# A change to a kernel

A Trainium2 kernel in raw Bass. Each change is traced through the code before it is run; then its result is given, and at the end why.

## The inputs

From the reference program:

~~~python
D_MODEL = 1024
BATCH = 1
SEQ = 512
DEPTH = 1
HEAD_DIM = 64
H_NSA = 4
H_DIL = 6
H_SB = 6
DIL_PAIRS = ((128, 1), (512, 4), (2048, 16))
N_DIL_GROUPS = len(DIL_PAIRS)
H_PER_DIL = H_DIL // N_DIL_GROUPS
CMP_LEN = 32
CMP_STRIDE = 16
CMP_HIDDEN = 128
SEL_BLOCK = 64
SEL_TOPK = 16
WIN_NSA = 512
Q_BLOCK = 128
D_FF = 4 * D_MODEL
N_SOFTMAX_HEADS = H_NSA + H_DIL
RMS_EPS = 1e-6
NEG_INF = -1e30
FORCE_BONUS = 1e4
NSA_Q_W = H_NSA * HEAD_DIM
NSA_KV_W = 6 * HEAD_DIM
NSA_GATE_W = 3 * H_NSA
DIL_W = 3 * H_DIL * HEAD_DIM
SB_W = 3 * H_SB * HEAD_DIM
D_PROJ = NSA_Q_W + NSA_KV_W + NSA_GATE_W + DIL_W + SB_W
PROJ_SPLITS = (NSA_Q_W, NSA_Q_W + NSA_KV_W, NSA_Q_W + NSA_KV_W + NSA_GATE_W,
               NSA_Q_W + NSA_KV_W + NSA_GATE_W + DIL_W)
D_CAT = (H_NSA + H_PER_DIL + H_SB) * HEAD_DIM
DEPTH_2 = 2
CHUNK = 64
N_MIXERS = 2
RWKV_HEAD = 64
RWKV_HEADS = D_MODEL // RWKV_HEAD
DECAY_LORA = 64
AAA_LORA = 64
MV_LORA = 32
GATE_LORA = 160
GN_EPS = 64e-5
CONV_WIDTH = 31
def setup_inputs(seed=0):
    out = dict(first_inputs(seed))
    for name, value in second_inputs(seed + 1).items():
        if name != "x":
            out[name + "_2"] = value
    return out
def setup_inputs(seed=0):
    import zlib
    import numpy as np
    out = dict(_drawn_inputs(seed))
    spreads = {}
    factors = {'norm_mix': 3.493,
     'qk_gain_nsa': 8.0,
     'qk_gain_dil': 8.0,
     'cmp_pe': 2.995,
     'mem_norm_g_2': 8.0,
     'norm_xattn_g_2': 8.0,
     'rwkv_w1_2': 3.434,
     'rwkv_w2_2': 3.43,
     'rwkv_ln_g_2': 3.316,
     'rwkv_ln_b_2': 8.0,
     'conv_b_in_2': 7.59,
     'conv_dw_b_2': 4.285,
     'conv_ln_g_2': 2.875,
     'conv_ln_b_2': 8.0,
     'conv_b_out_2': 5.16}
    for name, (base, spread) in spreads.items():
        noise = np.random.default_rng([zlib.crc32(name.encode()), seed]).standard_normal(out[name].shape)
        drawn = base * np.exp(spread * noise) if base else spread * noise
        out[name] = jnp.asarray(drawn.astype(out[name].dtype))
    for name, factor in factors.items():
        out[name] = (out[name] * factor).astype(out[name].dtype)
    return out
~~~

## The kernel

This version passes the check below. Parts that the changes do not touch are left out, as marked.

~~~python
from contextlib import ExitStack
import numpy as np
import concourse.bass as bass
from concourse import mybir
F32 = mybir.dt.float32
F32R = mybir.dt.float32r
ACT = mybir.ActivationFunctionType
ALU = mybir.AluOpType
AX = mybir.AxisListType
P = 128
T = 512
D = 1024
KD = D // P
HD = 64
NB = T // P
MEM = 256
RING = 4
# ... lines 18 to 21 left out
NEG = -1e30
T_Q, T_CMP, T_KSEL, T_KWIN, T_V, T_DQ, T_DK, T_DV, T_SQ, T_SK, T_SV = 0, 2, 3, 4, 5, 6, 9, 12, 15, 18, 21
N_PROJ = 24
V_TILES = [T_V, T_DV, T_DV + 1, T_DV + 2, T_SV, T_SV + 1, T_SV + 2]
START = 0
F1 = 4096
# ... lines 28 to 34 stand in the diff
             ("cb_in", 16), ("cdw", 8 * TAPS), ("cdw_b", 8), ("cln_g", 8), ("cln_b", 8), ("cb_out", 8),
             ("fdw0", 44 * 3), ("fdw1", 44 * 3), ("gains", 6)]
VEC = {}
_at = 0
for _n, _s in VEC_SIZES:
    VEC[_n] = _at
    _at += _s
N_VEC = _at
HEAD_TILES = 10
WIDE = P
CONST_SIZES = [("ident", 128), ("blockones", 128), ("negtri", 128), ("m4", 512), ("cum", 130), ("eye", 64), ("own", 2 * HEAD_TILES - 2 + WIDE),
# ... lines 46 to 57 left out
        self.sem = nc.alloc_semaphore(name)
# ... lines 59 to 63 left out
        self.sem, self.base = signal.sem, signal.base
    def __call__(self, n):
        return self.base + n
class Arena:
    def __init__(self, k, start):
        self.k, self.at = k, start
    def tile(self, name, *shape, dtype=F32):
        self.k.tiles += 1
        t = self.k.nc.alloc_sbuf_tensor_at(f"{name}_{self.k.tiles}", [P, *shape], dtype, offset=self.at)
        self.at += 4 * int(np.prod(shape))
        return t
    def split(self, name, *shape):
        return Halves(self.tile(f"{name}_hi", *shape, dtype=F32R), self.tile(f"{name}_lo", *shape, dtype=F32R))
# ... lines 77 to 83 left out
    def tile(self, name, shape, dtype):
        self.tiles += 1
        return self.nc.sbuf_tensor(f"{name}_{self.tiles}", shape, dtype)
# ... lines 87 to 92 left out
    def marks(self, *names):
        self.sig(*names)
        out = [Mark(self.signals[n]) for n in names]
        return out if len(out) > 1 else out[0]
    def advance(self, count, *names):
        for n in names:
            self.signals[n].base += count
# ... lines 100 to 115 left out
        self.hi = stack.enter_context(k.tile(f"{name}_hi", [P, *shape], F32R))
        self.lo = stack.enter_context(k.tile(f"{name}_lo", [P, *shape], F32R))
class Halves:
    def __init__(self, hi, lo):
        self.hi, self.lo = hi, lo
def as_float(t):
    return t.bitcast(F32)
class Start:
# ... lines 124 to 131 left out
        self.vecs, self.consts, self.made = k.marks("vecs_landed", "consts_landed", "made")
        self.marks = k.marks("squared", "squares_added", "ahead_hi", "ahead_lo")
        self.free, self.used, self.hi, self.lo = k.sig("bank_free", "chunk_used", "weights_hi", "weights_lo")
        self.hi, self.lo = k.marks("weights_hi", "weights_lo")
# ... lines 136 to 142 left out
    def sync(self, sp):
        k = self.k
        for m in range(KD):
            sp.dma_start(k.x[:, m, :], self.a["x"][:, m, :]).then_inc(self.landed[m].sem, 16)
            if m % 2:
                n = m // 2
                sp.dma_start(k.raw[:, n, :], k.wall[k.first + n]).then_inc(self.slots[n].sem, 16)
    def tensor(self, pe):
        pe.wait_ge(self.made.sem, self.made(2 + len(self.EPS)))
    def scalar(self, act):
        k = self.k
        sq, ac, hi, lo = self.marks
        act.dma_start(k.vecs[:, :], self.a["vecs"]).then_inc(self.vecs.sem, 16)
        act.dma_start(k.consts[:, :], self.a["consts"][:, 0:N_KEEP]).then_inc(self.consts.sem, 16)
        act.wait_ge(self.vecs.sem, self.vecs(16))
        for m in range(KD):
            act.wait_ge(self.landed[m].sem, self.landed[m](16))
            act.activation(self.hs.hi[:, m, :], k.x[:, m, :], ACT.Copy, scale=k.vec("norm_mix", m)).then_inc(hi.sem, 1)
# ... lines 161 to 163 left out
            if m in (1, 3):
                n = m // 2
                act.wait_ge(self.slots[n].sem, self.slots[n](16))
                act.activation(k.w.hi[:, n, :], k.raw[:, n, :], ACT.Copy).then_inc(self.hi.sem, 1)
        act.wait_ge(self.consts.sem, self.consts(16))
        act.wait_ge(self.made.sem, self.made(2 + len(self.EPS)))
    def vector(self, v):
        k = self.k
        sq, ac, hi, lo = self.marks
# ... lines 173 to 178 left out
        v.wait_ge(self.vecs.sem, self.vecs(16))
        def rest(m):
            v.wait_ge(hi.sem, hi(m + 1))
            v.scalar_tensor_tensor(self.hs.lo[:, m, :], k.x[:, m, :], k.vec("norm_mix", m), as_float(self.hs.hi[:, m, :]),
                                   ALU.mult, ALU.subtract).then_inc(lo.sem, 1)
# ... lines 184 to 192 left out
        sq, ac, hi, lo = self.marks
# ... lines 194 to 201 left out
def open_ring(k, arena, n_chunks):
    rests = Arena(k, arena.at)
    k.raw, k.w = arena.tile("raw", RING, 1024), Halves(arena.tile("w_hi", RING, 1024, dtype=F32R), None)
    k.w.lo = rests.tile("w_lo", RING, 1024, dtype=F32R)
# ... lines 206 to 226 left out
class Linear:
    def __init__(self, k, m_tiles, kt, src, act=None, vector=None, pool=None, width=T, feed=None, unroll=False,
                 norm=False, bank=0, ready=None, prev=None, fill=None, release=False, middle=None, packed=False, held=0, early=0):
        self.held, self.early = held, early
        self.k, self.kt, self.src, self.act, self.evict, self.pool = k, kt, src, act, vector, pool
        self.width, self.feed, self.norm, self.bank, self.ready, self.unroll = width, feed, norm, bank, ready, unroll
        self.prev, self.fill, self.middle = prev, fill, middle
# ... lines 234 to 237 left out
        self.marks = k.marks("chunk_used", "bank_free", "weights_hi", "weights_lo", "fed")
# ... lines 239 to 247 left out
        self.raw, self.w, self.slots = k.raw, k.w, k.slots()
# ... lines 249 to 251 left out
        self.summed = k.marks("tile_summed")
# ... lines 253 to 258 left out
    def sync(self, sp):
        used, free, hi_r, lo_r, fed = self.marks
        lead = self.lead
        def load(i, j):
# ... lines 263 to 270 left out
            sp.dma_start(self.raw[:, s, :], source).then_inc(self.slots[s].sem, 16)
# ... lines 272 to 277 left out
    def tensor(self, pe):
        k, src, kt, per, width = self.k, self.src, self.kt, self.per, self.width
        used, free, hi_r, lo_r, fed = self.marks
        summed, root, inverse, added = self.norm_marks
# ... lines 282 to 304 left out
        for i in range(self.n_groups) if by_tile else passes(
# ... lines 306 to 320 left out
            for j in range(4):
# ... lines 322 to 339 left out
                if self.norm and first_group and j == 0:
                    pe.wait_ge(added.sem, added(0))
                    pe.matmul(k.ps[:, other, :], k.ones[:, :], k.squares[:, :], start=True, stop=True
                              ).then_inc(summed.sem, 1)
    def through(self, m):
        return self.kt + self.early if self.early and m == 0 else (m + 1) * self.kt
    def packed_tile(self, pe, m, out, first, last):
        kt, src, width, early = self.kt, self.src, self.width, self.early
        used, lo_r = self.marks[0], self.marks[3]
        for q in range(first, last):
# ... lines 350 to 364 left out
            elif q == kt - 1:
                mm.then_inc(self.summed.sem, 1)
    def split_hi(self, e, i, n):
        used, free, hi_r, lo_r, fed = self.marks
# ... lines 369 to 372 left out
        e.activation(self.w.hi[:, s, :], self.raw[:, s, :], ACT.Copy).then_inc(hi_r.sem, 1)
    def split_lo(self, e, i, n):
        used, free, hi_r, lo_r, fed = self.marks
# ... lines 376 to 380 left out
    def wait_summed(self, e, m):
        used, through = self.marks[0], self.through(m)
        if through % 8 == 0:
            e.wait_ge(used.sem, used(through // 8))
        else:
            e.wait_ge(self.summed.sem, self.summed(sum(1 for t in range(m + 1) if self.through(t) % 8)))
# ... lines 387 to 398 left out
    def scalar(self, e):
        k, per = self.k, self.per
        used, free, hi_r, lo_r, fed = self.marks
        summed, root, inverse, added = self.norm_marks
# ... lines 403 to 409 left out
        if self.norm:
            self.split_step(0, 0, step)
            self.split_step(0, 1, step)
            e.wait_ge(summed.sem, summed(1))
# ... lines 414 to 427 left out
        used, free, hi_r, lo_r, fed = self.marks
# ... lines 429 to 445 left out
    def vector(self, e):
        k = self.k
        summed, root, inverse, added = self.norm_marks
# ... lines 449 to 458 left out
def run(k, *stages):
    with k.nc.Block() as block:
        @block.sync
        def _(sp):
# ... lines 463 to 465 left out
        def _(pe):
# ... lines 467 to 469 left out
        def _(act):
# ... lines 471 to 473 left out
        def _(g):
# ... lines 475 to 477 left out
        def _(v):
# ... lines 479 to 486 left out
def copy_out(k, out, scale=1.0, width=T):
    used, free = k.marks("chunk_used", "bank_free")
    def act(e, i, j):
        e.wait_ge(used.sem, used(i * 4 + (j + 1)))
        e.activation(dyn(out, i * 4 + j)[:, 0:width], k.ps[:, j, 0:width], ACT.Copy, scale=scale).then_inc(free.sem, 1)
    return act
class ClosingTile:
# ... lines 494 to 521 left out
    def sums(self, pe, h):
        product, added, squared, summed, root, inverse, spread = self.closing
# ... lines 524 to 527 left out
        mm.then_inc(summed.sem, 1)
    def spreads(self, pe, h):
        k, (product, added, squared, summed, root, inverse, spread) = self.k, self.closing
# ... lines 531 to 534 left out
    def tile(self, pe):
        k, last = self.k, self.last
        pe.wait_ge(last.evicted.sem, last.evicted(KD - 4 + RING))
        self.side(pe, 0, {})
        pe.wait_ge(last.added.sem, last.added(KD - 1))
        for b in range(4):
            pe.matmul(k.ps[:, 4 + b, 0:1], k.squares[:, b * P:(b + 1) * P], k.ones[:, 0:1], start=True, stop=False)
        pe.wait_ge(last.evicted.sem, last.evicted(KD - 1 + RING))
        self.side(pe, 1, {4: lambda pe: self.sums(pe, 0), 8: lambda pe: self.spreads(pe, 0)})
        self.sums(pe, 1)
        self.spreads(pe, 1)
    def squares(self, act):
        k, (product, added, squared, summed, root, inverse, spread) = self.k, self.closing
        act.wait_ge(self.last.added.sem, self.last.added(KD - 2))
        for h in range(2):
            act.wait_ge(added.sem, added(h + 1))
            act.activation(self.last.squared[:, 1, self.SIDES[h]], k.x[:, KD - 1, self.SIDES[h]], ACT.Square).then_inc(squared.sem, 1)
            act.wait_ge(summed.sem, summed(h + 1))
# ... lines 553 to 576 left out
def residual(k, kt, src, tmp, per=1, bias=None, squares=True, gain=None, feed=None, early=None, bank=0, ready=None, prev=None,
             packed=False, fill=None, closing=False, interleaved=0):
    used, free, sq, ac = k.marks("chunk_used", "bank_free", "squared", "squares_added")
    hi_r, lo_r = k.marks("ahead_hi", "ahead_lo")
    sqt, ahead = tmp.squared, k.ahead
    def rest(e, m):
        e.wait_ge(hi_r.sem, hi_r(m + 1))
        e.scalar_tensor_tensor(ahead.lo[:, m, :], k.x[:, m, :], k.vec(gain, m), as_float(ahead.hi[:, m, :]), ALU.mult,
                               ALU.subtract).then_inc(lo_r.sem, 1)
# ... lines 586 to 604 left out
    def act(e, i, j):
# ... lines 606 to 616 left out
        e.activation(ahead.hi[:, m, :], k.x[:, m, :], ACT.Copy, scale=k.vec(gain, m)).then_inc(hi_r.sem, 1)
# ... lines 618 to 638 left out
class Heads:
# ... lines 640 to 646 left out
    def __init__(self, k, a, pj, start, kc, vc, top, pr_at):
# ... lines 648 to 661 left out
        self.raw = start.sq[:, :, :].rearrange("p a t -> p (a t)")[:, 0:32 * N_CMP].rearrange("p (j n) -> p j n", n=N_CMP)
# ... lines 663 to 667 left out
        self.rt, self.stacked = roots.tile("hn_rt", T), roots.tile("hn_hi", T, dtype=F32R)
# ... lines 669 to 693 left out
        at = self.pr[:, self.TILES[n][0], :].rearrange("p (b t) -> p b t", b=NB)
# ... lines 695 to 699 left out
        for half in range(2):
# ... lines 701 to 777 left out
    def keys(self, v):
# ... lines 779 to 809 left out
    def turn(self, pe, i):
# ... lines 811 to 819 left out
    def turned(self, act, i):
# ... lines 821 to 823 left out
class Projection:
# ... lines 825 to 830 left out
    def __init__(self, k, a, st, pr, vt, gates, cat, hs, pieces):
# ... lines 832 to 834 left out
        self.sp, self.at, self.gw, self.valid = tile("sb_sp", 1280), tile("sb_at", 1280), tile("gates_w", KD, 12), \
            tile("valid", 1)
        self.parts, self.negs = Split(st, k, "sb_parts", 1280), st.enter_context(k.tile("negs", [P, 2, P], F32R))
        self.used, self.free, self.inverse = k.marks("chunk_used", "bank_free", "inverse")
# ... lines 839 to 848 left out
    def linear(self, hs, ready):
        return Linear(self.k, N_PROJ, KD, hs, act=self.in_scalar, vector=self.in_vector, pool=self.in_pool,
                      fill=self.in_tensor, unroll=True, norm=True, ready=ready, middle=self.amid)
# ... lines 852 to 857 left out
    def in_tensor(self, pe, t):
# ... lines 859 to 863 left out
        h, part = self.step(t)
# ... lines 865 to 899 left out
        h, part = self.step(t)
# ... lines 901 to 925 left out
        h, part = self.step(t)
# ... lines 927 to 963 left out
        h, part = self.step(4 * i + j)
# ... lines 965 to 979 left out
    def turn(self, pe, i):
# ... lines 981 to 984 left out
    def turned(self, act, i):
# ... lines 986 to 1031 left out
        for n, part in enumerate((self.parts.hi, self.parts.lo)):
# ... lines 1033 to 1110 left out
class Softmax:
    NM, L, W, E, NMM, EL = range(6)
# ... lines 1113 to 1124 left out
        free = Arena(k, start.hs_at)
# ... lines 1126 to 1131 left out
        self.part = Linear(k, KD, 3, Halves(pj.cat.hi[:, 3:6, :], pj.cat.lo[:, 3:6, :]), packed=True, unroll=True)
# ... lines 1133 to 1147 left out
    def at(self, qb, u):
        if qb:
            return self.k.ps[:, (qb * self.U + u) % 4, 0:self.width(u, qb)]
        bank, c = (1, 2, 0, 3, 1, 2)[u // 8 * 2 + u % 2], u % 8 // 2 * P
        return self.k.ps[:, bank, c:c + self.width(u, qb)]
    def sync(self, sp):
        self.part.sync(sp)
    def tensor(self, pe):
        k, pr, vt, kc, vc, units = self.k, self.pr, self.vt, self.kc, self.vc, self.units
        U, part, probs, width, between, pt = self.U, self.part, self.probs, self.width, self.between, self.pt
        added, projected = self.part.marks[1], self.pj.free
        sc, bi, scaled, scaled_v, tr = k.sig("scores", "biased", "scaled_by_pool", "scaled_by_vector", "transposed")
# ... lines 1160 to 1164 left out
        def scores(qb, u):
            g = qb * U + u
            qt, half, key = units[u][:3]
# ... lines 1168 to 1180 left out
            keys = kc[o:o + 64, 0:w_] if key is None else pr[o:o + 64, key, 0:w_]
            pe.matmul(self.at(qb, u), pr[o:o + 64, qt, qb * P:(qb + 1) * P], keys,
                      start=True, stop=True).then_inc(sc.sem, 1)
        def turn(qb, u):
# ... lines 1185 to 1243 left out
        U, part, probs, stats, width, between = self.U, self.part, self.probs, self.stats, self.width, self.between
        added, NM = self.part.marks[1], self.NM
        sc, bi, ex, wt, scaled = k.sig("scores", "biased", "exps", "weights", "scaled_by_pool")
        scaled_v, tr, oh, oe, sm = k.sig("scaled_by_vector", "transposed", "mixer_out_hi", "mixer_out", "small_steps")
# ... lines 1248 to 1312 left out
    def scalar(self, act):
        k, cat, units, U, part, probs = self.k, self.cat, self.units, self.U, self.part, self.probs
        stats, width, pt, NM, L, E = self.stats, self.width, self.pt, self.NM, self.L, self.E
        NMM = self.NMM
        bi, ex, tr, pt_r, pv = k.sig("biased", "exps", "transposed", "transposed_out", "pv_done")
# ... lines 1318 to 1323 left out
        def merged(qb):
            act.wait_ge(sm.sem, sm(5 * qb + 1))
            for j in range(2):
                act.activation(stats(qb, E)[:, j:6:2], stats(qb, NM)[:, 12 + j:18:2], ACT.Exp,
                               scale=-1.0, bias=stats(qb, NMM)[:, j:j + 1]).then_inc(mg.sem, 1)
# ... lines 1329 to 1360 left out
    def gpsimd(self, gp):
        k, U, part, probs, stats, W = self.k, self.U, self.part, self.probs, self.stats, self.W
# ... lines 1363 to 1381 left out
def first_block(k, a):
    nc = k.nc
    with ExitStack() as outer:
# ... lines 1385 to 1410 left out
        room = Arena(k, low + 128 * 1024)
        tmp = Scratch(room.tile("sqr", 2, T))
        with nc.Block() as block:
            @block.vector
            def _(v):
# ... lines 1416 to 1424 left out
def mlp(k, room, hid, tmp, ready, early):
    half = F1 // P // 2
# ... lines 1427 to 1429 left out
        used, free, whole_r, hi, lo = k.marks("chunk_used", "bank_free", "hidden_whole", "hidden_hi", "hidden_lo")
        def act(e, i, j, free=free, hi=hi):
# ... lines 1432 to 1445 left out
        stages.append(Linear(k, half, KD, k.ahead, act=act, vector=vector, norm=(n == 0), bank=4, prev=KD,
                             ready=ready if n == 0 else None))
# ... lines 1448 to 1450 left out
        stages.append(residual(k, half, hid, tmp, per=2, squares=(n == 1), ready=made, prev=half, early=early if n else None))
    return stages
class Feed:
    def __init__(self, rec, i, whole, before=None):
        self.k, self.rec, self.i, self.whole, self.before = rec.k, rec, i, whole, before
        self.n = whole.shape[1]
        self.marks = rec.k.marks("mix_based", "mix_made", "fed_hi", "fed")
# ... lines 1458 to 1460 left out
        based, made, hi, fed = self.marks
# ... lines 1462 to 1467 left out
        based, made, hi, fed = self.marks
# ... lines 1469 to 1473 left out
        based, made, hi, fed = self.marks
# ... lines 1475 to 1479 left out
        based, made, hi, fed = self.marks
# ... lines 1481 to 1483 left out
class MixInputs:
# ... lines 1485 to 1488 left out
        self.marks = k.marks("summed", "root", "inverse", "squares_added")
# ... lines 1490 to 1494 left out
    def tensor(self, pe):
        k, rec = self.k, self.rec
        summed, root, inverse, added = self.marks
# ... lines 1498 to 1509 left out
    def scalar(self, act):
        k, rec = self.k, self.rec
        summed, root, inverse, added = self.marks
# ... lines 1513 to 1539 left out
    def vector(self, v):
        k, rec = self.k, self.rec
        summed, root, inverse, added = self.marks
# ... lines 1543 to 1579 left out
class Recurrence:
    C = 8
    L = 64
    ORDER = (0, 4, 1, 5, 2, 6, 3, 7)
    def __init__(self, k, a, low):
        self.k, self.a = k, a
        at = lambda kb: Arena(k, low + 1024 * kb)
# ... lines 1587 to 1597 left out
        self.inner_a, self.rt = Arena(k, k.root_at).tile("inner_a", T, dtype=F32R), Arena(k, k.root_at).tile("kk_rt", T)
# ... lines 1599 to 1604 left out
        s.at = rates.at
# ... lines 1606 to 1618 left out
        self.W, self.Q, self.S = late.tile("W", NB, 2, 64), late.tile("Q", NB, 2, 64), late.tile("S", self.C, 64)
        self.turned = (self.q1, self.q2), (late.tile("blocks4", 32, 32), late.tile("blocks5", 32, 32))
# ... lines 1621 to 1637 left out
    def half(self, hh):
# ... lines 1639 to 1648 left out
    def build(self):
        k = self.k
        used, self.free = k.marks("chunk_used", "bank_free")
# ... lines 1652 to 1654 left out
        keys = Linear(k, KD, KD, self.xs, act=self.keys_scalar, vector=self.keys_vector, ready=self.feed_k.handed,
                      fill=self.keys_tensor, release=True, unroll=True)
# ... lines 1657 to 1662 left out
        values = Linear(k, KD, KD, self.xs, act=self.values_scalar, vector=self.values_vector, middle=self.values_middle, ready=self.feed_v.handed,
                        fill=self.values_tensor, unroll=True)
# ... lines 1665 to 1689 left out
    def keys_tensor(self, pe, t):
        k, wait, done = self.k, self.wait, self.done
# ... lines 1692 to 1711 left out
    def keys_scalar(self, act, i, j):
        k, wait, done = self.k, self.wait, self.done
# ... lines 1714 to 1719 left out
        act.activation(self.sq[:, t % 2, :], k.ps[:, j, :], ACT.Square, scale=k.vec("k_k", t)).then_inc(self.k_free.sem, 1)
# ... lines 1721 to 1779 left out
        k, wait, done = self.k, self.wait, self.done
# ... lines 1781 to 1788 left out
        k, wait, done = self.k, self.wait, self.done
# ... lines 1790 to 1802 left out
        wait, done = self.wait, self.done
# ... lines 1804 to 1807 left out
        wait, done = self.wait, self.done
# ... lines 1809 to 1829 left out
        k, wait, done = self.k, self.wait, self.done
# ... lines 1831 to 1843 left out
        wait, done = self.wait, self.done
# ... lines 1845 to 1865 left out
    def values_tensor(self, pe, t):
# ... lines 1867 to 1873 left out
        k, wait = self.k, self.wait
# ... lines 1875 to 1887 left out
        at = slice(8 * (p % 4), 8 * (p % 4) + 8)
# ... lines 1889 to 1898 left out
        k, wait, done = self.k, self.wait, self.done
# ... lines 1900 to 1915 left out
    def solve_steps(self, v, batch):
        wait, done = self.wait, self.done
# ... lines 1918 to 1941 left out
        turned, straight = self.turned[batch]
# ... lines 1943 to 1945 left out
    def place(self, g, p):
        wait, done = self.wait, self.done
# ... lines 1948 to 1952 left out
        turned, straight = self.turned[p // 4]
        at = slice(8 * (p % 4), 8 * (p % 4) + 8)
# ... lines 1955 to 1961 left out
        k, wait, done = self.k, self.wait, self.done
# ... lines 1963 to 2301 left out
class GroupNorm:
# ... lines 2303 to 2326 left out
    def sync(self, sp):
# ... lines 2328 to 2331 left out
        for n in range(2):
            sp.dma_start(k.raw[:, n, :], k.wall[k.first + n]).then_inc(self.slots[n].sem, 16)
        sp.dma_start(self.wb[:, :, :], a["lora_b"][:, 2:4, :]).then_inc(ld.sem, 16)
        for n in range(2, k.lead):
            if n >= RING:
                sp.wait_ge(lo_r.sem, lo_r(n - RING + 1))
            sp.dma_start(k.raw[:, n % RING, :], k.wall[k.first + n]).then_inc(self.slots[n % RING].sem, 16)
# ... lines 2339 to 2349 left out
    def tensor(self, pe):
        k, y = self.k, self.y
        me, ce, sq, va, rt, iv, sp_r, go, n1, n2, nd, zh, zl = self.marks
        squared, summed, root, inverse, normed, hi, fed = self.memory
# ... lines 2354 to 2368 left out
        pe.matmul(k.ps[:, 4, 0:MEM], k.ones[:, :], self.sqm[:, 0, :], start=True, stop=True).then_inc(summed.sem, 1)
    def fill(self, pe, t):
# ... lines 2371 to 2379 left out
    def scalar(self, act):
        k, y = self.k, self.y
        me, ce, sq, va, rt, iv, sp_r, go, n1, n2, nd, zh, zl = self.marks
        squared, summed, root, inverse, normed, hi, fed = self.memory
# ... lines 2384 to 2391 left out
        def split(n):
            act.wait_ge(self.slots[n].sem, self.slots[n].base + 16)
            act.activation(k.w.hi[:, n, :], k.raw[:, n, :], ACT.Copy).then_inc(hi_r.sem, 1)
# ... lines 2395 to 2404 left out
        act.wait_ge(summed.sem, summed(1))
        act.activation(k.root[:, 0:MEM], k.ps[:, 4, 0:MEM], ACT.Sqrt, scale=1.0 / D, bias=k.bias[1e-6]).then_inc(root.sem, 1)
        act.wait_ge(va.sem, va(KD))
        act.activation(self.rtt[:, :], k.ps[:, 2, :], ACT.Sqrt, scale=1.0 / 64, bias=k.bias[64e-5]).then_inc(rt.sem, 1)
# ... lines 2409 to 2420 left out
    def gpsimd(self, g):
# ... lines 2422 to 2428 left out
        for n in range(AHEAD):
            g.wait_ge(hi_r.sem, hi_r(n + 1))
            g.tensor_tensor(k.w.lo[:, n, :], k.raw[:, n, :], as_float(k.w.hi[:, n, :]), ALU.subtract).then_inc(lo_r.sem, 1)
# ... lines 2432 to 2434 left out
        g.tensor_tensor(self.gw_lo[:, :], self.wb[:, 0, :], as_float(self.gw_hi[:, :]), ALU.subtract).then_inc(low.sem, 1)
    def vector(self, v):
        k, y = self.k, self.y
        whole, low, rounded, remainder = self.gains
        me, ce, sq, va, rt, iv, sp_r, go, n1, n2, nd, zh, zl = self.marks
        squared, summed, root, inverse, normed, hi, fed = self.memory
# ... lines 2441 to 2457 left out
        v.wait_ge(rt.sem, rt(1))
# ... lines 2459 to 2461 left out
        v.tensor_tensor(self.gw_rest[64:96, :], self.wb[64:96, 1, :], as_float(self.gw_rest[64:96, :]), ALU.subtract
                        ).then_inc(low.sem, 1)
        v.wait_ge(rounded.sem, rounded(1))
        v.tensor_tensor(self.rows[64:P, :], self.rtt[64:P, :], as_float(self.rows[64:P, :]), ALU.subtract).then_inc(remainder.sem, 1)
# ... lines 2466 to 2473 left out
        def rest(m):
            v.wait_ge(zh.sem, zh(m + 1))
            v.tensor_tensor(self.z.lo[:, m, :], y[:, m, :], as_float(self.z.hi[:, m, :]), ALU.subtract).then_inc(zl.sem, 1)
# ... lines 2477 to 2485 left out
class MemoryKeys:
    def __init__(self, k, km, vt, turned):
        self.k, self.km, self.vt, self.raw = k, km, vt, turned
        self.used, self.free, self.tr, self.te = k.marks("chunk_used", "bank_free", "transposed", "transposed_out")
        k.advance(4, "transposed", "transposed_out")
    def taken(self, act, bank, m):
        act.wait_ge(self.used.sem, self.used(m + 1))
# ... lines 2493 to 2506 stand in the diff
        for n in range(4):
            act.wait_ge(self.tr.sem, self.tr(n + 1))
            act.activation(self.vt[:, n % 2, (n // 2) * 512:(n // 2) * 512 + 512], self.k.ps[:, 4 + n, :], ACT.Copy
                           ).then_inc(self.te.sem, 1)
class Attention:
    U = 16
    def __init__(self, k, km, vt, at):
# ... lines 2514 to 2516 left out
        self.out = Halves(at(0).tile("os_hi", KD, T, dtype=F32R), at(64).tile("os_lo", KD, T, dtype=F32R))
# ... lines 2518 to 2522 left out
    def queries(self, ready):
# ... lines 2524 to 2533 left out
        return Linear(k, KD, KD, k.ahead, vector=vector, act=act, fill=self.tensor_step, norm=True, bank=4, unroll=True,
# ... lines 2535 to 2543 left out
    def tensor_step(self, pe, t):
        k = self.k
        sc, mx, ex, rc, wt, tr, te, po, oh, oe = self.marks
# ... lines 2547 to 2557 left out
        if n is not None:
# ... lines 2559 to 2565 left out
            mm.then_inc(tr.sem, 1)
# ... lines 2567 to 2578 left out
    def vector_step(self, v, t):
        k, st = self.k, self.st
        sc, mx, ex, rc, wt, tr, te, po, oh, oe = self.marks
# ... lines 2582 to 2590 left out
        if n is not None:
            v.wait_ge(oh.sem, oh(n + 1))
            v.tensor_tensor(self.out.lo[:, n, :], k.ps[:, self.out_bank(n), :], as_float(self.out.hi[:, n, :]), ALU.subtract
                            ).then_inc(oe.sem, 1)
    def scalar_step(self, act, t):
        k, st = self.k, self.st
        sc, mx, ex, rc, wt, tr, te, po, oh, oe = self.marks
        for u in self.units(t):
            act.wait_ge(mx.sem, mx(u + 1))
            if u >= 4:
                act.wait_ge(tr.sem, tr(u // 2 - 1))
# ... lines 2602 to 2604 left out
        if n is not None:
            h, qb = n // 2, 2 * (n % 2)
            act.wait_ge(tr.sem, tr(n + 1))
# ... lines 2608 to 2621 left out
            self.tensor_step(pe, t)
    def vector(self, v):
        for t in range(KD, 13):
            self.vector_step(v, t)
    def scalar(self, act):
        for t in range(KD, 13):
# ... lines 2628 to 2644 stand in the diff
        self.linear = Linear(k, 2 * KD, KD, k.ahead, act=self.inputs_scalar, vector=self.inputs_vector, pool=self.inputs_pool,
# ... lines 2646 to 2652 stand in the diff
    def memory(self, keys, ms):
        self.keys = keys
        return Linear(self.k, 2 * KD, KD, ms, act=self.memory_scalar, vector=self.memory_vector, fill=self.memory_tensor,
                      width=MEM, bank=4, prev=0, unroll=True)
# ... lines 2657 to 2668 stand in the diff
            return
        f = 2 * i + j // 2
        v.wait_ge(self.scaled.sem, self.scaled(2 * f + 1))
        v.wait_ge(self.sig_r.sem, self.sig_r(f + 1))
        v.scalar_tensor_tensor(u[:, f, TAPS - 1:], k.ps[:, 4 + j - 1, :], k.vec("cb_in", f), sg[:, f % 2, :],
                               ALU.add, ALU.mult).then_inc(self.free.sem, 2)
        self.taps_vector(v, self.BOUNDS[f], self.BOUNDS[f + 1])
    def taps_vector(self, v, first, last):
        k = self.k
        for pair, n in (divmod(at, self.PAIR_OPS) for at in range(first, last)):
            base = pair * self.PAIR_OPS
            m, t = 2 * pair + n % 2, PE_TAPS + n // 2
            bank = k.ps[:, m % 4, :]
            if n < 2:
                v.wait_ge(self.summed.sem, self.summed(m + 1))
            else:
                v.wait_ge(self.added.sem, self.added(base + n - 1))
            v.scalar_tensor_tensor(bank, self.u[:, m, t:t + T], self.tap(m, t), bank, ALU.mult, ALU.add
# ... lines 2687 to 2707 stand in the diff
        act.wait_ge(self.scaled.sem, self.scaled(2 * f + 2))
        if f >= 2:
# ... lines 2710 to 2721 stand in the diff
            act.activation(self.y[:, m, :], self.k.ps[:, m % 4, :], ACT.Identity, bias=self.k.vec("cdw_b", m)
                           ).then_inc(self.kept.sem, 1)
    def mean_tensor(self, pe, m):
        pe.wait_ge(self.kept.sem, self.kept(max(m, 4) + 1))
        mm = pe.matmul(self.k.ps[:, 0, :], self.k.ones[:, :], self.y[:, m, :], start=(m == 0), stop=(m == KD - 1))
# ... lines 2727 to 2729 left out
        sq = self.norm[2]
        pe.wait_ge(sq.sem, sq(m + 1))
        mm = pe.matmul(self.k.ps[:, 1, :], self.k.ones[:, :], self.sq[:, m, :], start=(m == 0), stop=(m == KD - 1))
        if m == KD - 1:
            mm.then_inc(self.norm[3].sem, 1)
# ... lines 2735 to 2744 stand in the diff
        k, y = self.k, self.y
        me, ce, sq, va, rt, iv, n1, n2, hi, fed = self.norm
        self.taps_vector(v, self.BOUNDS[KD], 4 * self.PAIR_OPS)
        v.wait_ge(me.sem, me(1))
        for m in range(KD):
            v.scalar_tensor_tensor(y[:, m, :], k.ps[:, 0, :], -1.0 / D, y[:, m, :], ALU.mult, ALU.add).then_inc(ce.sem, 1)
        v.wait_ge(rt.sem, rt(1))
        v.reciprocal(k.ps[:, 2, :], self.rt[:, :]).then_inc(iv.sem, 1)
        v.wait_ge(iv.sem, iv(1))
        def rest(m):
            v.wait_ge(hi.sem, hi(m + 1))
            v.tensor_tensor(self.out.lo[:, m, :], y[:, m, :], as_float(self.out.hi[:, m, :]), ALU.subtract
# ... lines 2757 to 2764 left out
    def memory_scalar(self, act, i, j):
        k, y, m = self.k, self.y, 4 * i + j
        me, ce, sq, va, rt, iv, n1, n2, hi, fed = self.norm
        self.keys.taken(act, 4, m)
# ... lines 2769 to 2774 left out
        if m == 14:
            act.wait_ge(va.sem, va(1))
            act.activation(self.rt[:, :], k.ps[:, 1, :], ACT.Sqrt, scale=1.0 / D, bias=k.bias[1e-5]).then_inc(rt.sem, 1)
# ... lines 2778 to 2783 left out
def conv_ffn(k, layer, at, tmp, ready, gain=None, closing=False):
    w0 = VEC[f"fdw{layer}"]
    a_ = Halves(at(64).tile("ffn_a_hi", FFN_PARTS[0], T, dtype=F32R), at(0).tile("ffn_a_lo", FFN_PARTS[0], T, dtype=F32R))
    room = at(88)
    sg, tm, ub = room.tile("ffn_s", 2, T), room.tile("ffn_t", 2, T), at(48).tile("ffn_u", 4, T + 2)
    padz = k.marks("zeroed")
# ... lines 2790 to 2792 left out
    for part, FT in enumerate(FFN_PARTS):
# ... lines 2794 to 2802 left out
        def vector(e, i, j, used=used, free=free, ub_r=ub_r, cv=cv, silu=silu, hi=hi, lo=lo, before=before):
# ... lines 2804 to 2811 left out
            for t in (2, 1, 0):
                for jj in range(2):
# ... lines 2814 to 2820 left out
                    else:
                        if before == 0 and m < 2 and t == 1:
                            e.wait_ge(padz.sem, padz(1))
# ... lines 2824 to 2829 left out
            e.tensor_tensor(a_.lo[:, f, :], tm[:, f % 2, :], as_float(a_.hi[:, f, :]), ALU.subtract).then_inc(lo.sem, 1)
        def pool(e, i, j, used=used):
            if i == 0 and j == 0:
                e.wait_ge(used.sem, used(1))
                e.memset(ub[:, :, 0:2], 0.0).then_inc(padz.sem, 1)
# ... lines 2835 to 2881 left out
def second_block(k, a, recurrence, result):
    nc = k.nc
    low, top = k.low, nc.sbuf_usable_end // 64 * 64 - 4 * 2 * KD * T
    at = lambda kb: Arena(k, low + 1024 * kb)
    assert low + 144 * 1024 <= top
    ring = at(96)
    k.raw, k.w = ring.tile("raw", RING, 1024), ring.split("w", RING, 1024)
    k.lead, k.first, k.limit = RING + AHEAD, k.chunk, k.n_chunks
    room = Arena(k, low + 151 * 1024)
    k.ahead = Arena(k, top).split("ahead", KD, T)
# ... lines 2892 to 2894 left out
    turned = Arena(k, top + 24 * 1024).tile("kv_turned", KD, MEM)
    z = Halves(at(0).tile("z_hi", KD, T, dtype=F32R), at(80).tile("z_lo", KD, T, dtype=F32R))
    gn = GroupNorm(k, a, recurrence, z, at(24).tile("mem", KD, MEM), at(16).tile("sqm", KD, MEM), ms, room, at(56))
    assert room.at <= top + 24 * 1024
    keys = MemoryKeys(k, km, vt, turned)
    def keys_scalar(act, i, j):
        m = 4 * i + j
        keys.taken(act, 0, m)
        if 2 <= m <= KD + 1:
            gn.rounded(act, m - 2)
    kv = Linear(k, 2 * KD, KD, ms, act=keys_scalar, width=MEM, ready=gn.fed, fill=gn.fill, unroll=True)
    out = residual(k, KD, z, tmp, gain="xattn0", ready=gn.handed, prev=0, fill=keys.turn, early=keys.turned)
    stages = [gn, kv, out]
    for layer in range(2):
# ... lines 2909 to 2911 left out
        ffn = conv_ffn(k, layer, at, tmp, os_.handed, gain="mix1" if layer == 0 else None,
                       closing=(layer == 1))
        stages += [q, attention, os_, *ffn]
        if layer:
            break
        conformer = Conformer(k, at, top, ffn[-1].handed, KD)
# ... lines 2918 to 2924 stand in the diff
def build(nc, a, out):
    k = Core(nc)
    k.wall = a["wall"]
    k.n_chunks = a["wall"].shape[0]
    k.x = nc.alloc_sbuf_tensor("x_stream", [P, KD, T], F32)
# ... lines 2930 to 2932 left out
    k.root = nc.alloc_sbuf_tensor("root", [P, T], F32)
    assert k.root_at == k.squares_at + 4 * T and nc.sbuf_base == k.root_at + 4 * T
    k.vecs = nc.alloc_sbuf_tensor("vecs", [P, N_VEC], F32)
# ... lines 2936 to 2940 left out
    k.ident = k.cst("ident", 128)
# ... lines 2942 to 2944 left out
    with ExitStack() as ring:
        ring.enter_context(k.tile("fence", [P, 2 * RING * 1024 + 16], F32))
        open_ring(k, Arena(k, k.low), N_PROJ + 6 + 64 + 3 * KD)
# ... lines 2948 to 2950 left out
def chunks(w):
    K, M = w.shape
    per = -(-K // 1024)
    full = np.zeros((per * 1024, M), w.dtype)
    full[:K] = w
    return np.ascontiguousarray(full.reshape(per, 8, P, M // P, P).transpose(3, 0, 2, 1, 4)).reshape(-1, P, 1024)
def stream(w, early=0):
    K, M = w.shape
    tiles = w.reshape(K // P, P, M // P, P).transpose(2, 0, 1, 3)
    if early:
        first = np.concatenate([tiles[0, :early], tiles[1, :early], tiles[0, early:], tiles[1, early:]])
# ... lines 2962 to 2967 left out
def layout(i):
# ... lines 2969 to 2988 left out
    vecs = {"norm_mix": col(n["norm_mix"][0]), "norm_mlp": col(n["norm_mlp"][0]), "mem_norm": col(n["mem_norm_g_2"]),
# ... lines 2990 to 3018 left out
def constants():
# ... lines 3020 to 3037 left out
    m, half = np.arange(2 * HEAD_TILES)[None] // 2, np.arange(2 * HEAD_TILES)[None] % 2
# ... lines 3039 to 3061 left out
~~~

## The check

Each version is built for the chip and then run in the instruction-level simulator with its race detector on. The run must end, and the outputs must be finite and agree with the reference within bounds. A version can fail by a data race, a semaphore race, a deadlock, NaN or inf, wrong values, a read of memory that it has not written, or a refusal by the build. The simulator fills memory that was never written with NaN and refuses most reads of bytes that still belong to an earlier tile.

## Change 1, to the kernel above

~~~diff
--- before.py
+++ after.py
@@ -28,7 +28,7 @@
 F2 = 2816
 FFN_PARTS = (12, 10)
 TAPS = 31
-PE_TAPS = 7
+PE_TAPS = 9
 VEC_SIZES = [("norm_mix", 8), ("norm_mlp", 8), ("mem_norm", 8), ("mix0", 8), ("mix1", 8),
              ("xattn0", 8), ("xattn1", 8), ("ffn0", 8), ("ffn1", 8), ("final", 8), ("mu", 48),
              ("w0", 8), ("a0", 8), ("k_k", 8), ("k_a", 8), ("r_k", 8), ("ln_g", 8), ("ln_b", 8),
@@ -2493,14 +2493,18 @@
         out = self.km[:, m, :] if m < KD else self.raw[:, m - KD, :]
         act.activation(out, self.k.ps[:, bank + m % 4, 0:MEM], ACT.Copy).then_inc(self.free.sem, 1)
     def turn(self, pe, t):
+        if t == 0:
+            self.turns(pe)
+        self.kept(pe, t)
+    def turns(self, pe):
         k = self.k
-        if t == 0:
-            pe.wait_ge(self.free.sem, self.free(2 * KD + RING))
-            for n in range(4):
-                mb, half = n % 2, n // 2
-                for q in range(4):
-                    mm = pe.transpose(k.ps[:, 4 + n, q * P:(q + 1) * P], self.raw[:, 4 * half + q, mb * P:(mb + 1) * P], k.ident)
+        pe.wait_ge(self.free.sem, self.free(2 * KD + RING))
+        for n in range(4):
+            mb, half = n % 2, n // 2
+            for q in range(4):
+                mm = pe.transpose(k.ps[:, 4 + n, q * P:(q + 1) * P], self.raw[:, 4 * half + q, mb * P:(mb + 1) * P], k.ident)
                 mm.then_inc(self.tr.sem, 1)
+    def kept(self, pe, t):
         if t == KD - 1:
             pe.wait_ge(self.te.sem, self.te(4))
     def turned(self, act):
@@ -2628,17 +2632,25 @@
             self.scalar_step(act, t)
 class Conformer:
     PAIR_OPS = 2 * (TAPS - PE_TAPS)
-    BOUNDS = (0, 0, 12, 34, 48, 70, 96, 118, 140)
+    BOUNDS = (0, 0, 11, 31, 44, 64, 88, 108, 128)
     def __init__(self, k, at, top, ready, prev):
         self.k = k
         room = at(17)
         self.u, self.sg = at(0).tile("conv_u", KD, T + TAPS - 1), room.tile("conv_s", 2, T)
-        self.rt, self.y, self.diag = room.tile("ln_rt", T), at(64).tile("conv_y", KD, T), at(80).tile("conv_dg", 4, PE_TAPS, P)
+        self.rt, self.y = room.tile("ln_rt", T), at(64).tile("conv_y", KD, T)
+        self.taps_hi, self.taps_lo = room.tile("taps_hi", KD, PE_TAPS, dtype=F32R), room.tile("taps_lo", KD, PE_TAPS)
+        diagonals, window, early_keys = at(80), at(56), Arena(k, at(56).at - 4 * PE_TAPS * P)
+        self.diag_hi = [diagonals.tile("conv_dg_hi", PE_TAPS, P, dtype=F32R) for _ in range(2)]
+        self.diag_lo = [a.tile("conv_dg_lo", PE_TAPS, P, dtype=F32R) for a in (diagonals, early_keys)]
+        self.W = T + PE_TAPS - 1
+        self.u_hi = [window.tile("conv_u_hi", self.W, dtype=F32R) for _ in range(2)]
+        self.u_lo = [a.tile("conv_u_lo", self.W, dtype=F32R) for a in (window, at(28))]
         self.sq = Arena(k, top).tile("ln_sq", KD, T)
         self.out = Halves(at(0).tile("ys_hi", KD, T, dtype=F32R), at(80).tile("ys_lo", KD, T, dtype=F32R))
         self.used, self.free, self.sig_r, self.scaled = k.marks("chunk_used", "bank_free", "sigmoid_made", "normed_sums")
         self.dg, self.padz, self.summed, self.added, self.kept = k.marks("diagonals", "zeroed", "taps_summed", "taps_added",
                                                                          "conv_taken")
+        self.parts, self.u_hi_r, self.u_lo_r = k.marks("tap_parts", "conv_u_hi", "conv_u_lo")
         self.norm = k.marks("gn_mean", "gn_centred", "gn_squared", "gn_var", "gn_root", "gn_inverse", "gn_scaled",
                             "gn_shifted", "fed_hi", "fed")
         self.handed = self.norm[9]
@@ -2646,7 +2658,9 @@
                              fill=self.inputs_tensor, unroll=True, norm=True, bank=4, ready=ready, prev=prev)
         k.advance(KD, "sigmoid_made", "taps_summed", "conv_taken")
         k.advance(2 * KD, "normed_sums")
-        k.advance(KD * PE_TAPS, "diagonals")
+        k.advance(2 * KD * PE_TAPS, "diagonals")
+        k.advance(2, "tap_parts")
+        k.advance(KD, "conv_u_hi", "conv_u_lo")
         k.advance(1, "zeroed", "gn_mean", "gn_var", "gn_root", "gn_inverse")
         k.advance(KD * (TAPS - PE_TAPS), "taps_added")
         k.advance(KD, "gn_centred", "gn_squared", "gn_scaled", "gn_shifted", "fed_hi", "fed")
@@ -2657,12 +2671,26 @@
     def tap(self, m, t):
         c = VEC["cdw"] + TAPS * m + t
         return self.k.vecs[:, c:c + 1]
+    def taps(self):
+        c = VEC["cdw"]
+        return self.k.vecs[:, c:c + KD * TAPS].rearrange("p (m t) -> p m t", t=TAPS)[:, :, 0:PE_TAPS]
     def inputs_pool(self, g, i, j):
         if i == 0 and j == 0:
             g.wait_ge(self.used.sem, self.used(1))
             g.memset(self.u[:, :, 0:TAPS - 1], 0.0).then_inc(self.padz.sem, 1)
+        if j % 2:
+            f = 2 * i + j // 2
+            g.wait_ge(self.u_hi_r.sem, self.u_hi_r(f + 1))
+            if f >= 2:
+                g.wait_ge(self.summed.sem, self.summed(f - 1))
+            g.tensor_tensor(self.u_lo[f % 2][:, :], self.u[:, f, 0:self.W], as_float(self.u_hi[f % 2][:, :]), ALU.subtract
+                            ).then_inc(self.u_lo_r.sem, 1)
     def inputs_vector(self, v, i, j):
         k, u, sg = self.k, self.u, self.sg
+        if i == 0 and j == 0:
+            v.wait_ge(self.parts.sem, self.parts(1))
+            v.tensor_tensor(self.taps_lo[:, :, :], self.taps(), as_float(self.taps_hi[:, :, :]), ALU.subtract
+                            ).then_inc(self.parts.sem, 1)
         v.wait_ge(self.used.sem, self.used(4 * i + j + 1))
         v.tensor_tensor(k.ps[:, 4 + j, :], k.ps[:, 4 + j, :], k.root[:, :], ALU.mult).then_inc(self.scaled.sem, 1)
         if j % 2 == 0:
@@ -2687,21 +2715,25 @@
                                    ).then_inc(self.added.sem, 1)
     def taps_tensor(self, pe, m):
         k = self.k
-        if m == 0:
-            pe.wait_ge(self.padz.sem, self.padz(1))
-        pe.wait_ge(self.free.sem, self.free(2 * m + 2 + RING))
-        pe.wait_ge(self.dg.sem, self.dg(PE_TAPS * (m + 1)))
+        pe.wait_ge(self.u_hi_r.sem, self.u_hi_r(m + 1))
+        pe.wait_ge(self.u_lo_r.sem, self.u_lo_r(m + 1))
+        pe.wait_ge(self.dg.sem, self.dg(2 * PE_TAPS * (m + 1)))
         if m >= 4:
             pe.wait_ge(self.kept.sem, self.kept(m - 3))
+        hi, lo, u_hi, u_lo = self.diag_hi[m % 2], self.diag_lo[m % 2], self.u_hi[m % 2], self.u_lo[m % 2]
         for t in range(PE_TAPS):
-            mm = pe.matmul(k.ps[:, m % 4, :], self.diag[:, m % 4, t, :], self.u[:, m, t:t + T], start=(t == 0),
-                           stop=(t == PE_TAPS - 1))
+            pe.matmul(k.ps[:, m % 4, :], hi[:, t, :], u_hi[:, t:t + T], start=(t == 0), stop=False)
+            pe.matmul(k.ps[:, m % 4, :], hi[:, t, :], u_lo[:, t:t + T], start=False, stop=False)
+            mm = pe.matmul(k.ps[:, m % 4, :], lo[:, t, :], u_hi[:, t:t + T], start=False, stop=(t == PE_TAPS - 1))
         mm.then_inc(self.summed.sem, 1)
     def inputs_tensor(self, pe, t):
         for m in {3: (0,), 4: (1,), 6: (2,), 8: (3,), 10: (4,), 12: (5,), 14: (6,)}.get(t, ()):
             self.taps_tensor(pe, m)
     def inputs_scalar(self, act, i, j):
         k = self.k
+        if i == 0 and j == 0:
+            act.activation(self.taps_hi[:, :, :], self.taps(), ACT.Copy).then_inc(self.parts.sem, 1)
+            self.diagonal(act, 0)
         if j % 2 == 0:
             return
         f = 2 * i + j // 2
@@ -2710,12 +2742,24 @@
             act.wait_ge(self.free.sem, self.free(2 * (f - 1) + RING))
         act.activation(self.sg[:, f % 2, :], k.ps[:, 4 + j, :], ACT.Sigmoid, bias=k.vec("cb_in", 8 + f)
                        ).then_inc(self.sig_r.sem, 1)
-        if f >= 4:
-            act.wait_ge(self.summed.sem, self.summed(f - 3))
-        for t in range(PE_TAPS):
-            act.activation(self.diag[:, f % 4, t, :], k.ident, ACT.Copy, scale=self.tap(f, t)).then_inc(self.dg.sem, 1)
+        if f == 0:
+            act.wait_ge(self.padz.sem, self.padz(1))
+        act.wait_ge(self.free.sem, self.free(2 * f + 2 + RING))
+        if f >= 2:
+            act.wait_ge(self.summed.sem, self.summed(f - 1))
+        act.activation(self.u_hi[f % 2][:, :], self.u[:, f, 0:self.W], ACT.Copy).then_inc(self.u_hi_r.sem, 1)
         if f in (4, 6):
             self.keep(act, f // 2 - 2)
+        if f + 1 < KD:
+            self.diagonal(act, f + 1)
+    def diagonal(self, act, m):
+        if m == 0:
+            act.wait_ge(self.parts.sem, self.parts(2))
+        if m >= 2:
+            act.wait_ge(self.summed.sem, self.summed(m - 1))
+        for out, part in ((self.diag_hi[m % 2], as_float(self.taps_hi)), (self.diag_lo[m % 2], self.taps_lo)):
+            for t in range(PE_TAPS):
+                act.activation(out[:, t, :], self.k.ident, ACT.Copy, scale=part[:, m, t:t + 1]).then_inc(self.dg.sem, 1)
     def keep(self, act, pair):
         act.wait_ge(self.added.sem, self.added(self.PAIR_OPS * (pair + 1)))
         for m in (2 * pair, 2 * pair + 1):
@@ -2735,10 +2779,12 @@
     def memory_tensor(self, pe, t):
         if t == 0:
             self.taps_tensor(pe, KD - 1)
-        for m in {6: (0, 1, 2), 7: (3, 4, 5), 11: (6, 7)}.get(t, ()):
+        for m in {6: (0, 1, 2), 7: (3, 4, 5), 12: (6, 7)}.get(t, ()):
             self.mean_tensor(pe, m)
-        for m in {13: (0, 1, 2, 3), 14: (4, 5, 6, 7)}.get(t, ()):
+        for m in {14: range(KD)}.get(t, ()):
             self.variance_tensor(pe, m)
+        if t == 2 * KD - 1:
+            self.keys.turns(pe)
     def memory_vector(self, v, i, j):
         if i or j:
             return
@@ -2918,7 +2964,7 @@
         again = MemoryKeys(k, km, vt, turned)
         kv = conformer.memory(again, ms)
         out = residual(k, KD, conformer.out, tmp, bias="cb_out", gain="xattn1", ready=conformer.handed, prev=2 * KD,
-                       fill=again.turn, early=again.turned)
+                       fill=again.kept, early=again.turned)
         stages += [conformer.linear, kv, out]
     run(k, *stages, FinalNorm(k, ffn[-1], result))
     close_ring(k)
~~~

### Trace

1. The diff in order.
 - PE_TAPS 7 to 9.
 - `turn` splits into `turns` (transposes, banks 4 to 7) and `kept`.
 - BOUNDS are new; `taps_hi`/`taps_lo`, two-slot `diag_hi`/`diag_lo`, `u_hi`/`u_lo` and semaphores `tap_parts`, `conv_u_hi`, `conv_u_lo` appear.
 - The advance counts change to match.
 - `inputs_pool` makes `u_lo`; `inputs_vector` makes `taps_lo`.
 - `taps_tensor` issues three F32R products per tap and drops its padz and free waits.
 - `inputs_scalar` makes `taps_hi`, `u_hi` and the diagonals.
 - `memory_tensor` moves mean (6,7) to t=12, all variance to t=14, and adds turns at t=15.
 - The residual's fill becomes `again.kept`.

2. Addresses, in bytes after low. `u` is 8·542·4 = 17344, under 17408. `sg` 4096 and `rt` 2048 end at 23552; the two tap tables add 288 each, ending at 24128. `u_lo[1]` occupies 28672 to 30752. `diag_lo[1]` occupies 52736 to 57344. `u_hi` pair and `u_lo[0]` run 57344 to 63584, under `y` at 65536. Diagonals run 81920 to 95744, under the ring at 98304. The new tiles do not overlap one another. The allocation of `km`, `vt` and `ms` is on left-out lines; `early_keys` names its region as keys, but this cannot be proved here.

3. Do early act writes meet the FFN's old bytes? `diagonal(act, 0)` runs at step (0,0), before any `used` wait of its own. FFN `a_.hi` spans 65536 to 90112 and was read by the last residual's matmuls. The linear has norm=True, and its scalar does `e.wait_ge(summed.sem, summed(1))` before its steps. That count comes from the PE product over `k.squares`, behind the earlier matmuls; the Trainium skill (TensorE) states that matmuls start and complete in program order. The reads are finished. `ffn_u` ends 32 bytes into `u_hi[0]`, which is written only after `free(2 * f + 2 + RING)`, so that closes too.

4. Tap parts: act writes `taps_hi` and increments to 1; vector waits `parts(1)`, writes `taps_lo`, increments to 2; act waits `parts(2)` before reading both. Can another increment meet parts(1)? Vector's own comes only after it, so no. Act's same-engine read of `taps_hi` is covered by that round trip.

5. Counts. Diagonals: 9 hi and 9 lo, so 18 per m, matching `2 * PE_TAPS * (m + 1)` and the advance of 144. PAIR_OPS is 44, four pairs 176, and `taps_added` advances by 8·22 = 176. BOUNDS ends at 128; `memory_vector` covers 128 to 176.

6. Window data: W = 520 covers the last slice, 8:520. For f=0, act waits padz(1), then free(2+RING), which vector raises by 2 after writing u[0]; then it writes `u_hi[0]`. Pool waits u_hi_r(1) and writes `u_lo[0]`. PE waits both parts plus dg(18). The removed padz and free waits hold through act. Vector's later taps wait `summed(m+1)`, which follows from the same chain, so its reads of the pad and of its own u are ordered.

7. Slot reuse. At f=2 act and pool both wait summed(1), which ends taps 0. `diagonal(act, 2)`, called at f=1, waits summed(1) too. At f=7 the wait is summed(6). Every two-slot overwrite is preceded by completion of its reader.

8. Does the deeper chain cycle? Act f=1 finishes with diagonal 2, needing taps 0 (t=3); those need diagonal 0, `u_hi` 0 and `u_lo` 0, all earlier. Act f=3 (tile 7) needs summed(3), taps 2 at t=6, whose inputs come from f=2. Act f=6 (tile 13) needs summed(6), taps 5 at t=12, whose `u_hi` comes from f=5. Vector f=1 waits summed(2), taps 1 at t=4, needing act f=1's `u_hi`, which needs only the free increment vector issued before its taps. No cycle appears in the printed lines. The pool's weight remainders interleave on left-out lines.

9. Bank reuse: taps 4 at t=10 needs kept(1). Act keeps pair 0 at f=4 after added(44), and BOUNDS[4] = 44 is reached at vector f=3. Taps 6 at t=14 needs kept(3), kept at f=6 after added(88); BOUNDS[6] = 88 is reached at f=5. Pair 2 starts at f=6 with summed(5), from t=10. The banks turn over in time.

10. The last taps, m=7, run at memory t=0 and read `diag_lo[1]`. If `km` starts at 48 KiB, its tile 3 is the first to overlap, and act writes that after used(4), later in PE order than taps 7. `vt` is written only after `tr`, later still.

11. Norm movement: mean (6,7) at t=12 waits kept(8); variance at t=14 waits sq(8); act at m=14 takes tile 14 before waiting va(1). The squares and keeps are on left-out lines. Later PE placement loosens their producers, and four banks let PE reach t=14.

12. Could `turns` at t=15 hang? It waits free(16+RING), which needs tile 15 evicted, so the fill must come after tile t's products. The call position is left out. The schedule points to after: taps 1 needs tile 3 and sits at t=4, taps 2 needs tile 5 at t=6, taps 6 needs tile 13 at t=14, one tile of slack each. Then act's `taken` for tile 15 frees the bank, and the transposes write banks 4 to 7 only once all evictions are done. Their `raw` source is overwritten by the residual's remainders only later.

13. Operands: pool's subtraction is wholly in SBUF, as GpSimd has no PSUM access; act's scale is a [P,1] column; the products fill one 512-wide bank. Hi products, hi·lo and lo·hi keep all but the tiny lo·lo term, so values stay near fp32.

14. Nothing printed fails. The riskiest new access is act's rewriting of the two-slot diagonals, closed by `act.wait_ge(self.summed.sem, self.summed(m - 1))`. Residual risk lies in the unseen fill position (a hang) and the unseen key and `ms` addresses. The forecast is that the version passes.

Verdict before the run: it passes the check (chance of passing: 73 in 100).

### Result

The version failed with a data race.

~~~text
PsumBankConflict: PSUM bank conflict (core 0): Activation READ(ps) and the earlier PE WRITE(ps) both use PSUM bank 4, partitions 0-31, and nothing orders them: the earlier instruction is PE instruction #5925 and engine Activation is only synchronized with PE instructions through #5922.
Prior Instruction I-12283 :  PE Matmult out=[dt.float32@ps_set+2432:[[4096, 128], [1, 128]]] in=[dt.float32@consts_set:[[1238, 128], [1, 128]], dt.float32@kv_turned_109_10873_set+768:[[2048, 128], [1, 128]]] start_tensor_calc=True stop_tensor_calc=True is_transpose=True tile_size=(128, 128) tile_position=(0, 0)  update:S[transposed]++1
Current Instruction I-17263 : ACT Activation wait:S[transposed]>=76 out=[dt.float32@vt_108_10872_set:[[2048, 128], [1, 512]]] in=[dt.float32@ps_set+2048:[[4096, 128], [1, 512]], 0, 1, 0] func=ActivationFunctionType.Copy  update:S[transposed_out]++1
~~~

## Trying a fix

The PE write at ps+2432 lies 384 columns into bank 4: `n` = 0, `q` = 3 in `turns`, and kv_turned+768 is likewise the fourth source. Activation waits for `transposed` >= 76, its `tr(1)`, yet is synchronized only through PE #5922, three instructions before #5925: the `q` = 0 transpose. When the change moved the loops out one level, it left `mm.then_inc(self.tr.sem, 1)` at its old depth, now inside `for q`. Each bank gives four increments, sixteen in all, against the four that `turned` waits for and `k.advance(4, "transposed", "transposed_out")` counts, so later bases are wrong too. A repair can count once per finished bank. Dedenting the increment serves both callers; raising the waits would spread the mistake. `taps_tensor` already increments outside its loop.

~~~diff
--- before.py
+++ after.py
@@ -2504,5 +2504,5 @@
             for q in range(4):
                 mm = pe.transpose(k.ps[:, 4 + n, q * P:(q + 1) * P], self.raw[:, 4 * half + q, mb * P:(mb + 1) * P], k.ident)
-                mm.then_inc(self.tr.sem, 1)
+            mm.then_inc(self.tr.sem, 1)
     def kept(self, pe, t):
         if t == KD - 1:
~~~

Each increment now rides on the fourth transpose of its bank, so `tr(n + 1)` covers every write that the copy reads, and the four increments match the advance. No address or wait changes. The remaining risk is a second fault in the conformer that this one hid: the fill position of `turns` at the last tile, or the unseen addresses of keys and `ms`. The trace found slack in the printed chains, so passing is the likelier outcome. Chance of passing: 85 in 100.

The patched version passed the check.

The pass confirms that with one increment per bank the copies in `turned` are ordered behind the transposes, and that the new placement of `turns` runs to the end. The pass alone does not show which caller met the race. The failing run's message points to the first call of `turns`, the early `keys.turn`: its wait ended exactly at the `q` = 0 transpose, whereas at a later call the base would be twelve too low. The patched version was not run on a chip. The patch cures the fault, gives up no part of the change, and serves the early `keys.turn` as well as the call at t = 15.

## Why change 1 failed

The deciding rule, from the code: `self.tr(n + 1)` covers bank 4 + n only if each bank increments once, on its last transpose. Before the change the increment closed each `for n` pass and did so. By the Trainium skill (TensorE) matmuls complete in program order. By the Trainium skill (PSUM) a TensorE write and a ScalarE read of one bank and quadrant at once raise `PSUM_COLLISION`; columns not yet transposed could also be copied out.

The trace in hindsight. Step 12 went wrong. It examined `turns` for the wait in front, for where the call falls, and for its banks and source, but not for its increment, and assumed that the moved body still signals as before. Step 1 recorded the hunk only as a split. Step 14's "Nothing printed fails" was false for the same reason, since the misplaced increment is printed in the diff.

Asking which transpose meets `self.tr(n + 1)`, or counting the increments against the advance, would have exposed it. Step 5 made that kind of count for the diagonals and the taps, but not for `transposed`.

Step 12 also looked only at the call at t=15. The earlier `keys.turn` reaches `turns` as well, at t = 0. The counts in steps 5 and 9 hold, and the patched version keeps them.

To carry over. When a diff re-indents a loop nest, check which loop each unchanged context line now belongs to, and recount any semaphore increment there against the marks' advance and against the first wait it must satisfy.
